# A change to a kernel

A Trainium2 kernel in raw Bass. Each change is traced through the code before it is run; then its result is given, and at the end why.

## The inputs

From the reference program:

~~~python
D_MODEL = 1024
BATCH = 1
SEQ = 1024
DEPTH = 2
GRID_W = 64
CTX_LEN = 256
N_MIXERS = 4
EPS = 1e-6
POOL_WINDOWS = (2, 4, 8, 16)
POOL_GROUPS = 4
POOL_GW = D_MODEL // POOL_GROUPS
LRU_WIDTH = D_MODEL
LRU_BLOCKS = 8
LRU_BW = LRU_WIDTH // LRU_BLOCKS
CONV_W = 4
LRU_C = 8.0
HEAD_DIM = 64
N_Q_HEADS = D_MODEL // HEAD_DIM
N_KV_HEADS = 4
Q_BLOCK = 128
ROPE_THETA = 10000.0
GMLP_HALF = 3 * D_MODEL
GMLP_GROUPS = 4
GMLP_GW = GMLP_HALF // GMLP_GROUPS
GMLP_CHUNK = 128
N_EXPERTS = 16
EXPERT_FF = D_MODEL
CAPACITY_FACTOR = 2
kernel_name = 'hybrid_interleaved_diffusion_block'
~~~

The reference program's inputs, by name, type and shape:

~~~text
x: float32 [1, 1024, 1024]
c: float32 [1, 1024]
ctx: float32 [1, 256, 1024]
c_ctx: float32 [1024]
mod_w: float32 [2, 1024, 6144]
mod_b: float32 [2, 6144]
pool_w: float32 [1, 4, 256, 256]
pool_scale: float32 [1, 1024]
lru_w_in: float32 [1, 1024, 2048]
lru_conv_w: float32 [1, 4, 1024]
lru_conv_b: float32 [1, 1024]
lru_wa: float32 [1, 2, 8, 128, 128]
lru_ba: float32 [1, 2, 1024]
lru_wx: float32 [1, 2, 8, 128, 128]
lru_bx: float32 [1, 2, 1024]
lru_lam: float32 [1, 2, 1024]
lru_w_out: float32 [1, 1024, 1024]
attn_w_qkv: float32 [0, 1024, 1536]
attn_q_gain: float32 [0, 64]
attn_k_gain: float32 [0, 64]
attn_w_o: float32 [0, 1024, 1024]
gmlp_w_in: float32 [0, 1024, 6144]
gmlp_ln_g: float32 [0, 3072]
gmlp_ln_b: float32 [0, 3072]
gmlp_w_s: float32 [0, 4, 128, 128]
gmlp_b_s: float32 [0, 4, 128]
gmlp_w_out: float32 [0, 3072, 1024]
moe_router: float32 [2, 1024, 16]
moe_w_gate: float32 [2, 16, 1024, 1024]
moe_w_up: float32 [2, 16, 1024, 1024]
moe_w_down: float32 [2, 16, 1024, 1024]
final_gain: float32 [1024]
~~~

## The kernel

This version passes the check below. Parts that the changes do not touch are left out, as marked.

~~~python
from contextlib import ExitStack, contextmanager
import concourse.bass as bass
from concourse import mybir
P = 128
D = 1024
KC = D // P
N_LAT, N_CTX = 1024, 256
T_LAT, T_CTX = N_LAT // P, N_CTX // P
TOK = N_LAT + N_CTX
EXPERTS = 16
SLOTS_LAT = 2 * N_LAT // EXPERTS
SLOTS_CTX = 2 * N_CTX // EXPERTS
WINDOWS = (2, 4, 8, 16)
EPS = 1e-6
RING = 4
CHUNK = 2048
MOD_BESIDE_POOL = 6
EXP_CHUNKS = 12
LRU_COLS = 11
BANK = 512
# ... lines 21 to 30 left out
ds = bass.ds
V_C, V_CC, V_PS, V_FG, V_LRU = 0, 8, 16, 24, 32
N_VECS = V_LRU + LRU_COLS * KC
class Core:
    def __init__(self, nc, io, stack):
        self.nc, self.io, self.stack = nc, io, stack
        self.stage_sems, self.stale_sems = [], []
        self.chunks = 0
        def sb(name, shape, dt=F32):
            return stack.enter_context(nc.sbuf_tensor(name, shape, dt))
        def lasting(name):
            return stack.enter_context(nc.semaphore(name))
        self.h_lat = nc.dram_tensor("h_lat", [N_LAT, D], F32).ap()
        self.h_ctx = nc.dram_tensor("h_ctx", [N_CTX, D], F32).ap()
        self.x_lat = nc.dram_tensor("x_lat", [N_LAT, D], F32).ap()
        self.x_ctx = nc.dram_tensor("x_ctx", [N_CTX, D], F32).ap()
        self.x_fin = nc.dram_tensor("x_fin", [N_LAT, D], F32).ap()
        self.o_lru = nc.dram_tensor("o_lru", [D, N_LAT], F32).ap()
        self.raw = [sb(f"raw{i}", [P, CHUNK]) for i in range(RING)]
# ... lines 50 to 58 left out
        self.raw_landed = [lasting(f"raw_landed{i}") for i in range(RING)]
# ... lines 60 to 62 left out
        self.chunk_done = lasting("chunk_done")
# ... lines 64 to 79 left out
def wait(eng, sem, value):
    if isinstance(value, int) and value <= 0:
        return
    eng.wait_ge(sem, value)
def landed(core, eng, first, e=0, per=0):
    eng.wait_ge(core.raw_landed[first % RING], e * (16 * per // RING) + 16 * (first // RING + 1))
def load_chunk(core, sp, first, src, dst=None, e=0, per=0):
    sp.wait_ge(core.chunk_done, e * per + (first + 1))
    place = core.raw[first % RING]
    sp.dma_start(place[:] if dst is None else dst(place), src).then_inc(core.raw_landed[first % RING], 16)
def chunk_done(core, eng, first, e=0, per=0):
    eng.wait_ge(core.chunk_done, e * per + (RING + first + 1))
# ... lines 92 to 97 left out
def expert_chunk(io, block, s, e):
    if s < 8:
        w = io["moe_w_up" if s % 2 else "moe_w_gate"][block]
        return w.rearrange("e (k p) f -> p e k f", p=P)[:, ds(e, 1), :, 256 * (s // 2):256 * (s // 2) + 256]
    w = io["moe_w_down"][block]
    return w.rearrange("e (k p) f -> p e k f", p=P)[:, ds(e, 1), 2 * (s - 8):2 * (s - 8) + 2, :]
def load_expert_chunk(core, sp, block, first, s, e=0):
    shape = dict(e=1, k=KC if s < 8 else 2)
    load_chunk(core, sp, first + s, expert_chunk(core.io, block, s, e),
               lambda place: place[:].rearrange("p (e k f) -> p e k f", **shape), e, EXP_CHUNKS)
def setup(core):
    nc, io = core.nc, core.io
    with ExitStack() as st:
        rows = st.enter_context(nc.sbuf_tensor("vec_rows", [N_VECS, P], F32))
# ... lines 112 to 115 left out
        with core.block() as block:
            @block.sync
            def _(sp):
                sp.dma_start(rows[:], io["vecs"]).then_inc(rows_landed, 16)
                sp.dma_start(brows[:], io["mod_b"]).then_inc(rows_landed, 16)
# ... lines 121 to 128 left out
            def _(pe):
                pe.wait_ge(rows_landed, 32)
                pe.wait_ge(made, 3)
                nc.tensor.transpose(turned[:, 0, 0:N_VECS], rows[:], core.ident[0:N_VECS, 0:N_VECS]).then_inc(turned_s, 1)
# ... lines 133 to 143 left out
class Modulation:
    BODY = 2
    def __init__(self, core, block, stack, start=0, strips=6 * D // BANK):
        nc = core.nc
        self.core, self.block, self.start, self.STRIPS = core, block, start, strips
        self.first = core.chunks
        core.chunks += 2 * strips
        self.row_banks = [stack.enter_context(nc.psum_tensor(f"mod{block}_{start}_rows{i}", [P, BANK], F32)) for i in range(2)]
        self.col_bank = stack.enter_context(nc.psum_tensor(f"mod{block}_{start}_cols", [P, BANK], F32))
        self.rows = [stack.enter_context(nc.sbuf_tensor(f"mod{block}_{start}_row{i}", [2, BANK], F32)) for i in range(2)]
# ... lines 154 to 162 left out
    def load(self, sp, between=None):
        w = self.core.io["mod_w"][self.block].rearrange("(h k p) (u m) -> p h k u m", p=P, h=2, m=BANK)
        for e, i in self.strips(self.core.nc.sync):
            for h in range(2):
                load_chunk(self.core, sp, self.first + 2 * i + h, w[:, h, :, ds(e * self.BODY + (self.start + i), 1), :],
                           lambda place: place[:].rearrange("p (k u m) -> p k u m", k=KC // 2, u=1), e, 2 * self.BODY)
            if between and isinstance(e, int) and i == self.BODY - 1:
                between()
    def products(self, pe):
        core, nc = self.core, self.core.nc
        def turn(i, count):
            pe.wait_ge(self.copied, count + 1)
            for c in range(BANK // P):
                last = nc.tensor.matmul(self.col_bank[:, ds(count * 8 + 2 * c, 2)], self.rows[i][:, c * P:(c + 1) * P],
                                        core.ident[0:2, 0:2], start=True, stop=True)
            last.then_inc(self.turned, 1)
        for e, i in self.strips(nc.tensor):
            strip = e * self.BODY + i
            wait(pe, self.copied, strip - 1)
            for h in range(2):
                at = self.first + 2 * i + h
                landed(core, pe, at, e, 2 * self.BODY)
                for k in range(KC // 2):
                    last = nc.tensor.matmul(self.row_banks[i][0:2, :], core.silu_c[:, KC // 2 * h + k, :],
                                            core.raw[at % RING][:, BANK * k:BANK * (k + 1)],
                                            start=h == 0 and k == 0, stop=h == 1 and k == KC // 2 - 1)
                last.then_inc(core.chunk_done, 1)
            if not isinstance(e, int) or strip > 0:
                turn(1 - i, strip - 1)
        turn(self.BODY - 1, self.STRIPS - 1)
    def copy_out(self, act):
        nc = self.core.nc
        for e, i in self.strips(nc.scalar):
            chunk_done(self.core, act, self.first + 2 * i + 1, e, 2 * self.BODY)
            wait(act, self.turned, e * self.BODY + (i - 1))
            nc.scalar.activation(self.rows[i][:], self.row_banks[i][0:2, :], ACT.Copy).then_inc(self.copied, 1)
    def finish(self, dve):
        core, nc = self.core, self.core.nc
# ... lines 201 to 211 left out
def modulation_stage(core, block, x, load, rstd):
    nc = core.nc
    tiles = x.shape[1]
    with ExitStack() as st:
        mod = Modulation(core, block, st)
        squares = st.enter_context(nc.sbuf_tensor("first_squares", [P, D], F32))
        eps = st.enter_context(nc.sbuf_tensor("first_eps", [P, 1], F32))
        x_landed, squared, root, rstd_ready = (core.sem(f"first_{n}") for n in ("x_landed", "squared", "root", "rstd_ready"))
        with core.block() as blk:
            @blk.sync
            def _(sp):
                def load_x():
                    for dst, src in load:
                        sp.dma_start(dst, src).then_inc(x_landed, 16)
                mod.load(sp, between=load_x)
# ... lines 227 to 230 left out
            def _(act):
                mod.copy_out(act)
                act.wait_ge(squared, tiles + 1)
                nc.scalar.activation(rstd, rstd, ACT.Sqrt, bias=eps[:], scale=1.0 / D).then_inc(root, 1)
            @blk.vector
            def _(dve):
                nc.vector.memset(core.unused[:], 0.0).then_inc(core.chunk_done, RING)
                nc.vector.memset(eps[:], EPS).then_inc(squared, 1)
                dve.wait_ge(x_landed, 16 * len(load))
                for t in range(tiles):
                    dve.wait_ge(squared, t + 1)
                    nc.vector.tensor_tensor_reduce(squares[:], x[:, t, :], x[:, t, :], 1.0, 0.0, ALU.mult, ALU.add,
                                                   accum_out=rstd[:, t:t + 1]).then_inc(squared, 1)
                mod.finish(dve)
                dve.wait_ge(root, 1)
                nc.vector.reciprocal(rstd, rstd).then_inc(rstd_ready, 1)
def broadcast_rows(core, name, wanted):
    nc = core.nc
    with ExitStack() as st:
# ... lines 250 to 254 left out
        with core.block() as blk:
# ... lines 256 to 269 left out
                                                start=True, stop=True)
                    last.then_inc(spread_ready, 1)
            @blk.scalar
            def _(act):
                for i, (row, _) in enumerate(wanted):
# ... lines 275 to 281 stand in the diff
    with ExitStack() as st:
        junk = st.enter_context(nc.sbuf_tensor(f"{name}_squares", [P, D], F32))
        ssq = [st.enter_context(nc.sbuf_tensor(f"{name}_ssq{i}", [P, 1], F32)) for i in range(2)]
        inverse = [st.enter_context(nc.sbuf_tensor(f"{name}_inverse{i}", [P, 1], F32)) for i in range(2)]
        eps = st.enter_context(nc.sbuf_tensor(f"{name}_eps", [P, 1], F32))
        h = [st.enter_context(nc.sbuf_tensor(f"{name}_h{i}", [P, D], F32)) for i in range(2)]
        turned = [st.enter_context(nc.psum_tensor(f"{name}_turned{i}", [P, 4, P], F32)) for i in range(4)]
        if router:
            w_router, logits = router
# ... lines 291 to 295 left out
        stored0, stored1, seeded, routed = (
            core.sem(f"{name}_{n}") if router else None for n in ("stored0", "stored1", "seeded", "routed"))
        stored = (stored0, stored1)
        copies = 2 if split else 1
        LAST = (tiles // 2 - 1, streams - 1, 1)
        def steps(engine):
            for e, stream in pairs(engine, streams):
                for i in range(2):
                    if i == 1:
                        before = (e, stream, 0)
                    elif isinstance(e, int) and e == 0:
                        before = None
                    else:
                        before = (e - 1, 0, 1)
                    yield before, (e, stream, i)
        def x_landed(eng, e):
            if isinstance(e, int) and e == 0:
                eng.wait_ge(first_landed, 16)
            else:
                eng.wait_ge(rest_landed, 16 * (len(load) - 1))
        with core.block() as blk:
            @blk.sync
            def _(sp):
                for n, (dst, src) in enumerate(load):
                    sp.dma_start(dst, src).then_inc(rest_landed if n else first_landed, 16)
                for dst, src in extra:
# ... lines 322 to 327 stand in the diff
                        for i in range(2):
                            sp.wait_ge(h_ready, e * 2 + (i + 1))
                            sp.dma_start(out[:, ds(e * 2 + (i - T_LAT * stream), 1), :], h[i][:].unsqueeze(1))\
                              .then_inc(stored[i], 16)
                    for i in range(2):
                        sp.wait_ge(stored[i], 16 * (tiles // 2))
                if seed:
                    sp.wait_ge(seeded, 16 * len(seed))
            @blk.scalar
            def _(act):
                def root_mean_square(e, i):
                    t = e * 2 + i
                    if load:
# ... lines 341 to 343 left out
                    nc.scalar.activation(junk[:], x[:, ds(t, 1), :].rearrange("p a d -> p (a d)"), ACT.Square,
# ... lines 345 to 347 left out
                def copy_lo(e, stream, i):
                    t = e * 2 + i
                    act.wait_ge(turned_lo, e * 2 + (i + 1))
                    if router:
                        wait(act, routed, e * 2 + (i - 1))
                        nc.scalar.activation(ht[i][:, 0:4, :], turned[2 * i][:], ACT.Copy).then_inc(out_lo, 1)
                    elif split:
                        nc.scalar.activation(split[0][:, 0:4, ds(t * P, P)], turned[2 * i][:], ACT.Copy).then_inc(out_lo, 1)
                        act.wait_ge(turned_hi, e * 2 + (i + 1))
                        nc.scalar.activation(split[0][:, 4:8, ds(t * P, P)], turned[2 * i + 1][:], ACT.Copy)\
                          .then_inc(out_lo, 1)
                    else:
                        nc.scalar.activation(into(0, t, stream), turned[2 * i][:], ACT.Copy).then_inc(out_lo, 1)
                if not known:
                    act.wait_ge(eps_set, 1)
                for before, (e, stream, i) in steps(nc.scalar):
                    if not known:
                        root_mean_square(e, i)
                    if before:
                        copy_lo(*before)
                copy_lo(*LAST)
            @blk.vector
            def _(dve):
                def scale(e, stream, i):
# ... lines 372 to 378 left out
                    if router:
                        wait(dve, stored[i], e * 16)
                    nc.vector.scalar_tensor_tensor(h[i][:], x[:, ds(t, 1), :].rearrange("p a d -> p (a d)"),
                                                   rstd[:, ds(t, 1)] if known else inverse[i][:], rows[:, 2 * stream, :],
                                                   ALU.mult, ALU.mult).then_inc(scaled, 1)
                    dve.wait_ge(scaled, t + 1)
                    nc.vector.tensor_tensor(h[i][:], h[i][:], rows[:, 2 * stream + 1, :], ALU.add).then_inc(h_ready, 1)
                def copy_hi(e, stream, i):
                    t = e * 2 + i
                    dve.wait_ge(turned_hi, e * 2 + (i + 1))
                    if router:
                        wait(dve, routed, e * 2 + (i - 1))
                        nc.vector.tensor_copy(ht[i][:, 4:8, :], turned[2 * i + 1][:]).then_inc(out_hi, 1)
                    elif split:
                        for n in range(2):
                            dve.wait_ge(out_lo, e * 4 + (2 * i + n + 1))
                            nc.vector.tensor_tensor(split[1][:, 4 * n:4 * n + 4, ds(t * P, P)], turned[2 * i + n][:],
                                                    split[0][:, 4 * n:4 * n + 4, ds(t * P, P)].bitcast(F32),
                                                    ALU.subtract).then_inc(out_hi, 1)
                    else:
                        nc.vector.tensor_copy(into(4, t, stream), turned[2 * i + 1][:]).then_inc(out_hi, 1)
                if not known:
                    nc.vector.memset(eps[:], EPS).then_inc(eps_set, 1)
                for before, this in steps(nc.vector):
                    scale(*this)
                    if before:
                        copy_hi(*before)
                copy_hi(*LAST)
            @blk.tensor
            def _(pe):
                def route(e, stream, i):
                    pe.wait_ge(out_lo, e * 2 + (i + 1))
                    pe.wait_ge(out_hi, e * 2 + (i + 1))
                    for k in range(KC):
                        last = nc.tensor.matmul(logits[:, ds((e * 2 + i) * EXPERTS, EXPERTS)], ht[i][:, k, :],
                                                w_router[:, k, :], start=k == 0, stop=k == KC - 1)
                    last.then_inc(routed, 1)
                if extra:
                    pe.wait_ge(extra_landed, 16 * len(extra))
                for before, (e, stream, i) in steps(nc.tensor):
# ... lines 419 to 427 left out
                    if router and before:
                        route(*before)
                if router:
                    route(*LAST)
def choice_stage(core, name, block, logits, streams, beside=None):
    nc = core.nc
    tiles = T_LAT + (T_CTX if streams == 2 else 0)
    rounds = SLOTS_LAT // 8
    with ExitStack() as st:
        def sb(n, shape, dt=F32):
            return st.enter_context(nc.sbuf_tensor(f"{name}_{n}", shape, dt))
        top, total, inv = sb("top", [P, tiles]), sb("total", [P, tiles]), sb("inv", [P, tiles])
        aff = sb("aff", [P, tiles, EXPERTS])
# ... lines 441 to 448 left out
        with core.block() as blk:
            @blk.vector
            def _(dve):
# ... lines 452 to 456 left out
                seen = logits[:, 0:tiles * EXPERTS].rearrange("p (t e) -> p t e", e=EXPERTS)
                nc.vector.memset(wide[:], -1.0)
                chain(nc.vector.tensor_reduce(top[:], seen, AX, ALU.max))
                chain(nc.vector.tensor_tensor(aff[:], seen, top[:].unsqueeze(2).to_broadcast([P, tiles, EXPERTS]),
                                              ALU.subtract))
# ... lines 462 to 464 left out
                ends = [(0, T_LAT, 0)] + ([(T_LAT, tiles, 32)] if streams == 2 else [])
# ... lines 466 to 506 left out
            def _(sp):
                if beside:
                    beside.load(sp)
                for s in range(RING):
                    load_expert_chunk(core, sp, block, core.chunks, s)
def experts_stage(core, name, block, streams, g2_rows, x_lat, x_ctx):
    nc, io = core.nc, core.io
    slots = SLOTS_LAT + (SLOTS_CTX if streams == 2 else 0)
    first = core.chunks
    core.chunks += EXPERTS * EXP_CHUNKS
    PLACES, LEAD = 6, 4
    h_cols = SLOTS_LAT + (2 * SLOTS_CTX if streams == 2 else 0) + SLOTS_LAT
    with ExitStack() as st:
        def sb(n, shape, dt=F32):
            return st.enter_context(nc.sbuf_tensor(f"{name}_{n}", shape, dt))
        def psum(n, banks=1):
            return st.enter_context(nc.psum_tensor(f"{name}_{n}", [P, banks * BANK], F32))
# ... lines 524 to 536 left out
        (hi_done, gathered, gathered_ctx, turned_s, x_hi_done, x_ready, gu_ready, part_done, sum_done, silu_done,
         prod_done, h_hi_done, h_ready, down_done, ctx_part_done, ctx_added, y_ready, scattered, scattered_ctx) = (
            core.sem(f"{name}_{n}") for n in (
                "hi_done", "gathered", "gathered_ctx", "turned", "x_hi_done", "x_ready", "gu_ready", "part_done",
# ... lines 541 to 548 left out
        def place_free(eng, s, e):
            if s < PLACES:
                before = s + EXP_CHUNKS - PLACES
                if before < 8:
                    wait(eng, gu_ready, e * KC)
                else:
                    wait(eng, down_done, e * 4 + (before - 8 + 1 - 4))
# ... lines 556 to 565 left out
        with core.block() as blk:
# ... lines 567 to 594 left out
            def _(pe):
# ... lines 596 to 610 left out
                def gate_up(e):
                    pe.wait_ge(x_ready, e * turns + turns)
                    for j in range(KC):
# ... lines 614 to 616 left out
                        for which in range(2):
                            at = (j // 2 * 2 + which) % PLACES
                            out = gu[j % 2][:, BANK * which:BANK * which + 2 * slots]
# ... lines 620 to 627 left out
                def down(e, r):
                    chunk_done(core, pe, first + 8 + r, e, EXP_CHUNKS)
                    pe.wait_ge(h_ready, e * KC + (2 * r + 2))
                    w = (8 + r) % PLACES
                    for kk in range(2):
# ... lines 633 to 636 left out
                        for c in range(2):
                            cols = slice(D * kk + BANK * c, D * kk + BANK * (c + 1))
                            hi, lo = w_hi[w][:, cols], w_lo[w][:, cols]
                            for n, (a, b) in enumerate(((lat_hi, hi), (lat_hi, lo), (lat_lo, hi))):
                                last = nc.tensor.matmul(y_sum[c][:], a, b, start=k == 0 and n == 0,
                                                        stop=k == KC - 1 and n == 2)
                            if streams == 2:
                                passes = ((ctx_both, hi, 2), (ctx_hi, lo, 1))
                                if k == KC - 1:
                                    passes = passes[::-1]
                                for n, (a, b, rows) in enumerate(passes):
                                    last = nc.tensor.matmul(y_ctx_sum[0:rows * SLOTS_CTX, BANK * c:BANK * (c + 1)], a, b,
# ... lines 649 to 661 left out
            def _(act):
                def weights_hi(s, e):
                    landed(core, act, first + s, e, EXP_CHUNKS)
                    place_free(act, s, e)
                    nc.scalar.activation(w_hi[s % PLACES][:], core.raw[(first + s) % RING][:], ACT.Copy).then_inc(hi_done, 1)
                def tokens_hi(e):
                    for g in range(turns):
                        bank, (ks, cols) = turn_views(g)
                        act.wait_ge(turned_s, e * turns + (g + 1))
                        nc.scalar.activation(x[:, ks, 0, cols], bank, ACT.Copy).then_inc(x_hi_done, 1)
                def context_part(e):
                    act.wait_ge(down_done, e * 4 + 4)
                    wait(act, y_ready, e * (2 * streams))
                    nc.scalar.activation(ctx_part[:], y_ctx_sum[SLOTS_CTX:2 * SLOTS_CTX, :], ACT.Copy)\
# ... lines 676 to 679 left out
                for e, is_last in experts(nc.scalar):
                    for t in range(EXP_CHUNKS):
                        j = t - 1
                        if t == 0 and streams == 2 and (not isinstance(e, int) or e > 0):
                            context_part(e - 1)
                        if 0 <= j < KC:
                            act.wait_ge(gu_ready, e * KC + (j + 1))
                            wait(act, sum_done, e * KC + (j - 1))
                            nc.scalar.activation(part[j % 2][:], gu_view(j, 1), ACT.Copy).then_inc(part_done, 1)
# ... lines 689 to 701 left out
            def _(dve):
                def weights_lo(s, e):
                    dve.wait_ge(hi_done, e * EXP_CHUNKS + (s + 1))
                    nc.vector.tensor_tensor(w_lo[s % PLACES][:], core.raw[(first + s) % RING][:],
                                            w_hi[s % PLACES][:].bitcast(F32), ALU.subtract).then_inc(core.chunk_done, 1)
                def tokens_lo(e):
                    for g in range(turns):
                        bank, (ks, cols) = turn_views(g)
                        dve.wait_ge(x_hi_done, e * turns + (g + 1))
                        nc.vector.tensor_tensor(x[:, ks, 1, cols], bank, x[:, ks, 0, cols].bitcast(F32), ALU.subtract)\
                          .then_inc(x_ready, 1)
                def product(j, e):
# ... lines 714 to 720 left out
                    if streams == 2:
                        nc.vector.tensor_tensor(h[:, j, slots:slots + SLOTS_CTX], prod[j % 2][:, SLOTS_LAT:],
                                                h[:, j, SLOTS_LAT:slots].bitcast(F32), ALU.subtract)
                    nc.vector.tensor_tensor(h[:, j, h_cols - SLOTS_LAT:], prod[j % 2][:, 0:SLOTS_LAT],
                                            h[:, j, 0:SLOTS_LAT].bitcast(F32), ALU.subtract).then_inc(h_ready, 1)
                def results(e):
                    dve.wait_ge(down_done, e * 4 + 4)
                    wait(dve, scattered, e * 16)
                    for c in range(2):
                        cols = slice(BANK * c, BANK * (c + 1))
                        nc.vector.scalar_tensor_tensor(y[:, cols], y_sum[c][:], core.gate_t[:, ds(e, 1)], g2_rows[:, 0, cols],
                                                       ALU.mult, ALU.mult).then_inc(y_ready, 1)
                    if streams == 2:
                        dve.wait_ge(ctx_part_done, e + 1)
                        wait(dve, scattered_ctx, e * 16)
                        for c in range(2):
                            cols = slice(BANK * c, BANK * (c + 1))
# ... lines 738 to 740 left out
                            nc.vector.scalar_tensor_tensor(y_ctx[:, cols], y_ctx[:, cols],
                                                           core.gate_t[0:SLOTS_CTX, ds(e + 32, 1)],
# ... lines 743 to 747 left out
                for e, is_last in experts(nc.vector):
                    for t in range(EXP_CHUNKS):
                        j = t - 1
                        if t == 0 and (not isinstance(e, int) or e > 0):
# ... lines 752 to 765 left out
def padded_place(ht):
    def into(k, t, stream):
        at = t * P + (OFF_CTX - N_LAT if stream else OFF_LAT)
        return ht[:, k:k + 4, ds(at, P)]
    return into
def pool_stage(core, ht, x, gain_rows):
    nc, io = core.nc, core.io
    tiles = T_LAT + T_CTX
    with ExitStack() as st:
        def sb(n, shape, dt=F32):
            return st.enter_context(nc.sbuf_tensor(f"pool_{n}", shape, dt))
# ... lines 777 to 785 left out
        with core.block() as blk:
            @blk.sync
            def _(sp):
                sp.dma_start(weights[:], io["pool_w"][0].rearrange("g (k p) d -> p (g k) d", p=P)).then_inc(loaded, 16)
                sp.dma_start(edge[:], io["edge"].partition_broadcast(P).rearrange("p (g s c) -> p g s c", g=len(WINDOWS), s=2))\
                  .then_inc(loaded, 16)
                mod.load(sp)
# ... lines 793 to 796 left out
            def _(dve):
# ... lines 798 to 803 left out
                for g, w in enumerate(WINDOWS):
                    h = ht[:, 2 * g:2 * g + 2, :]
                    src, reach = h, 0
                    for level in range(g + 1):
# ... lines 808 to 810 left out
                        else:
                            n = 1 << (level - 1)
                            lo = 2 * n
                            chain(nc.vector.tensor_tensor(dst[:, :, lo:PADDED - lo + 1], src[:, :, lo - n:PADDED - lo + 1 - n],
                                                          src[:, :, lo + n:PADDED - lo + 1 + n], ALU.add))
                        src = dst
                    ends = [OFF_LAT, OFF_LAT + N_LAT - PAD, OFF_CTX, OFF_CTX + N_CTX - PAD]
                    for i, at in enumerate(ends):
                        inv = edge[:, g, i % 2, :].unsqueeze(1).to_broadcast([P, 2, PAD])
                        chain(nc.vector.tensor_tensor(edge_mean[:, :, i, :], src[:, :, at:at + PAD], inv, ALU.mult))
                        chain(nc.vector.tensor_tensor(edge_mean[:, :, i, :], edge_mean[:, :, i, :], h[:, :, at:at + PAD],
                                                      ALU.subtract))
                    for at, n in ((OFF_LAT, N_LAT), (OFF_CTX, N_CTX)):
                        chain(nc.vector.scalar_tensor_tensor(h[:, :, at:at + n], src[:, :, at:at + n], 1.0 / w,
                                                             h[:, :, at:at + n], ALU.mult, ALU.subtract))
# ... lines 826 to 828 left out
                for t in range(tiles):
# ... lines 830 to 839 left out
            def _(pe):
                mod.products(pe)
                pe.wait_ge(pooled, len(WINDOWS))
                for t in range(tiles):
                    wait(pe, scaled, 2 * (t - 1))
                    at = t * P + (OFF_CTX - N_LAT if t >= T_LAT else OFF_LAT)
                    for g in range(len(WINDOWS)):
                        for k in range(2):
                            last = nc.tensor.matmul(out[t % 2][g // 2][:, 256 * (g % 2):256 * (g % 2) + 256],
# ... lines 849 to 854 stand in the diff
    core.chunks += KC
    half = KC * P
    unroll = RING
    segments = ((0, BANK), (BANK, BANK), (N_LAT, N_CTX))
    with ExitStack() as st:
        def sb(n, shape, dt=F32):
            return st.enter_context(nc.sbuf_tensor(f"lru_{n}", shape, dt))
# ... lines 862 to 866 left out
        x, x_hi, x_lo = sb("x", [P, TOK]), sb("x_hi", [P, TOK], F32R), sb("x_lo", [P, TOK], F32R)
# ... lines 868 to 875 left out
        (gw_landed0, gw_landed1, hi_done, gw_hi_done, gw_done, par_set, x_ready, y_ready, first_tap, conv, x_hi_done,
         x_split, y_done, gates, g_done, powers, roots, step, summed, stored, o_ready) = (core.sem(f"lru_{n}") for n in (
             "gw_landed0", "gw_landed1", "hi_done", "gw_hi_done", "gw_done", "par_set", "x_ready", "y_ready",
             "first_tap", "conv", "x_hi_done", "x_split", "y_done", "gates", "g_done", "powers", "roots", "step", "summed", "stored",
             "o_ready"))
        gw_landed = (gw_landed0, gw_landed1)
        CONV = 6
        STEPS = 10
        def blocks(engine):
            for i in range(unroll):
                yield 0, i
            with engine.Fori(1, KC // unroll) as e:
                for i in range(unroll):
                    yield e, i
        def before(e, i):
# ... lines 891 to 897 stand in the diff
            @blk.sync
# ... lines 899 to 911 stand in the diff
                with nc.gpsimd.Fori(0, KC) as b:
                    pool.wait_ge(step, b * STEPS + STEPS)
                    nc.gpsimd.tensor_tensor(r[0][:, lat], r[0][:, lat], r[1][:, lat], ALU.add).then_inc(summed, 1)
                    pool.wait_ge(summed, b + 1)
# ... lines 916 to 918 left out
                    pool.dma_start(core.o_lru.rearrange("(b p) t -> p b t", p=P)[:, ds(b, 1), :],
# ... lines 920 to 922 left out
            def _(pe):
                for e, i in blocks(nc.tensor):
                    b = e * unroll + i
                    w = (w_hi[i % 2], w_lo)
                    chunk_done(core, pe, first + i, e, unroll)
                    wait(pe, conv, b * CONV)
# ... lines 929 to 946 left out
                    for g in range(4):
                        for n, (at, size) in enumerate(segments):
                            wait(pe, g_done, b * 12 + (3 * g + n - 2))
                            for m, (gate_w, t) in enumerate(((gw_hi, x_hi), (gw_hi, x_lo), (gw_lo, x_hi))):
# ... lines 951 to 954 left out
            def _(act):
                def weights_hi(e, i):
                    landed(core, act, first + i, e, unroll)
                    wait(act, y_ready, e * unroll + (i - 1))
                    nc.scalar.activation(w_hi[i % 2][:], core.raw[i][:], ACT.Copy).then_inc(hi_done, 1)
                def gate_weights_hi(e, i):
# ... lines 961 to 969 stand in the diff
                    act.wait_ge(par_set, b * 2 + 2)
                    for g in range(4):
                        out = (r[0], r[1], gi[0], gi[1])[g]
                        if g == 1:
                            wait(act, stored, b * 16)
                        for n, (at, size) in enumerate(segments):
                            act.wait_ge(gates, b * 12 + (3 * g + n + 1))
                            nc.scalar.activation(out[:, at:at + size], g_sum[n][:, 0:size], ACT.Sigmoid,
                                                 bias=par[:, 5 + g:6 + g]).then_inc(g_done, 1)
                    act.wait_ge(g_done, b * 12 + 6)
                    for d, m, out in ((0, 0, a), (0, 1, q), (0, 2, r), (1, 0, a), (1, 1, q), (1, 2, r)):
                        if m == 2:
# ... lines 982 to 1013 stand in the diff
                        nc.vector.tensor_tensor(gi[d][:], gi[d][:], x[:], ALU.mult).then_inc(step, 1)
# ... lines 1015 to 1022 stand in the diff
                        dve.wait_ge(step, b * STEPS + (d + 1))
                        nc.vector.tensor_tensor(gi[d][:], gi[d][:], q[d][:], ALU.mult).then_inc(step, 1)
                        done += 1
                        dve.wait_ge(step, b * STEPS + done)
                        turn = slice(None, None, -1) if d else slice(None)
                        c, l = slice(N_LAT, TOK), slice(0, N_LAT)
                        nc.vector.tensor_tensor_scan(r[d][:, c][:, turn], a[d][:, c][:, turn], gi[d][:, c][:, turn], 0.0,
                                                     ALU.mult, ALU.add).then_inc(step, 1)
                        done += 1
                        dve.wait_ge(step, b * STEPS + done)
                        end = N_LAT if d else TOK - 1
                        nc.vector.tensor_tensor_scan(r[d][:, l][:, turn], a[d][:, l][:, turn], gi[d][:, l][:, turn],
                                                     r[d][:, end:end + 1], ALU.mult, ALU.add).then_inc(step, 1)
                        done += 1
                    assert done == STEPS
                for e, i in blocks(nc.vector):
                    b = e * unroll + i
                    par = params[i % 2]
                    wait(dve, roots, e * (2 * unroll) + 2 * (i - 1))
                    nc.vector.tensor_copy(par[:, 0:LRU_COLS], core.vec[:, ds(b * LRU_COLS + V_LRU, LRU_COLS)]).then_inc(par_set, 1)
                    nc.vector.tensor_copy(par[:, LRU_COLS:LRU_COLS + 6], decay[:, ds(b * 6, 6)]).then_inc(par_set, 1)
                    dve.wait_ge(hi_done, b + 1)
                    wait(dve, y_ready, b)
# ... lines 1046 to 1054 stand in the diff
                        for s, (at, size) in enumerate(seqs):
                            lo, hi = at + max(0, -shift), at + size - max(0, shift)
                            if n:
                                dve.wait_ge(conv, b * CONV + (2 * n + s - 1))
# ... lines 1059 to 1064 stand in the diff
def decay_stage(core, decay):
    nc = core.nc
    terms = 9
    lam = core.vec[:, V_LRU:V_LRU + LRU_COLS * KC].rearrange("p (b c) -> p b c", c=LRU_COLS)[:, :, LRU_COLS - 2:]
    with ExitStack() as st:
# ... lines 1070 to 1101 left out
def out_stage(core, x, gain_row, load):
    nc, io = core.nc, core.io
    first = core.chunks
    core.chunks += KC
    with ExitStack() as st:
        hi = [st.enter_context(nc.sbuf_tensor(f"out_hi{i}", [P, KC, D], F32R)) for i in range(2)]
        lo = [st.enter_context(nc.sbuf_tensor(f"out_lo{i}", [P, KC, D], F32R)) for i in range(2)]
        change = st.enter_context(nc.sbuf_tensor("out_change", [P, D], F32))
        sums = [[st.enter_context(nc.psum_tensor(f"out_sums{i}{n}", [P, BANK], F32)) for n in range(2)] for i in range(2)]
        x_landed, hi_done, product, scaled, added = (core.sem(f"out_{n}") for n in (
            "x_landed", "hi_done", "product", "scaled", "added"))
# ... lines 1113 to 1138 stand in the diff
                    wait(dve, added, t)
                    for n in range(2):
                        nc.vector.tensor_tensor(change[:, BANK * n:BANK * n + BANK], sums[t % 2][n][:],
                                                gain_row[:, BANK * n:BANK * n + BANK], ALU.mult).then_inc(scaled, 1)
                    dve.wait_ge(scaled, 2 * t + 2)
                    nc.vector.tensor_tensor(x[:, t, :], x[:, t, :], change[:], ALU.add).then_inc(added, 1)
            @blk.tensor
            def _(pe):
                for t in range(T_LAT):
# ... lines 1148 to 1154 stand in the diff
                                                        w[:, k, BANK * n:BANK * n + BANK],
                                                        start=k == 0 and m == 0, stop=k == KC - 1 and m == 2)
                    last.then_inc(product, 1)
def final_stage(core, src, gain_row, dst):
    nc = core.nc
    with ExitStack() as st:
# ... lines 1161 to 1163 left out
        ssq, rstd, eps = (st.enter_context(nc.sbuf_tensor(f"fin_{n}", [P, c], F32)) for n, c in (
            ("ssq", T_LAT), ("rstd", T_LAT), ("eps", 1)))
# ... lines 1166 to 1168 left out
        with core.block() as blk:
            @blk.sync
            def _(sp):
                for t in range(T_LAT):
                    sp.dma_start(x[:, t, :], src[t * P:t * P + P, :]).then_inc(x_landed[t], 16)
# ... lines 1174 to 1187 left out
            def _(dve):
                nc.vector.memset(eps[:], EPS).then_inc(eps_set, 1)
                for t in range(T_LAT):
                    dve.wait_ge(root, t + 1)
                    nc.vector.reciprocal(rstd[:, t:t + 1], ssq[:, t:t + 1]).then_inc(inverse, 1)
                    dve.wait_ge(inverse, t + 1)
                    nc.vector.scalar_tensor_tensor(y[:, t, :], x[:, t, :], rstd[:, t:t + 1], gain_row, ALU.mult, ALU.mult)\
                      .then_inc(done, 1)
def program(nc, io, out):
    tokens = "(t p) d -> p t d"
    with ExitStack() as st:
        core = Core(nc, io, st)
        setup(core)
        x_in = [io["x"][0], io["ctx"][0]]
        x_dram = [core.x_lat, core.x_ctx]
        spans = [slice(0, T_LAT), slice(T_LAT, T_LAT + T_CTX)]
        with ExitStack() as s0:
            x = s0.enter_context(nc.sbuf_tensor("x0", [P, T_LAT + T_CTX, D], F32))
            rstd = s0.enter_context(nc.sbuf_tensor("rstd0", [P, T_LAT + T_CTX], F32))
            modulation_stage(core, 0, x, [(x[:, spans[s], :], x_in[s].rearrange(tokens, p=P)) for s in range(2)], rstd[:])
            rows = s0.enter_context(nc.sbuf_tensor("rows0", [P, 4, D], F32))
            scales = [(rows[:, 2 * s + n, :], core.mod_col(0, 1 - n, s)) for s in range(2) for n in range(2)]
            broadcast_rows(core, "rows0a", scales)
            with ExitStack() as s1:
                ht = s1.enter_context(nc.sbuf_tensor("ht0", [P, KC, PADDED], F32))
                clear_padding(core, ht)
                norm_stage(core, "norm0a", x, rows, T_LAT + T_CTX, into=padded_place(ht), rstd=rstd)
                gains = s1.enter_context(nc.sbuf_tensor("pool_gain", [P, 2, KC], F32))
                pool_gains(core, gains)
                broadcast_rows(core, "rows0b", [(rows[:, s, :], gains[:, s, :]) for s in range(2)])
                pool_stage(core, ht, x, rows)
            scales = [(rows[:, 2 * s + n, :], core.mod_col(0, 4 - n, s)) for s in range(2) for n in range(2)]
            broadcast_rows(core, "rows0c", scales)
            feed_forward_choice(core, 0, 2, x, rows, [(x_dram[s].rearrange(tokens, p=P), x[:, spans[s], :]) for s in range(2)])
# ... lines 1222 to 1225 left out
        with ExitStack() as s0:
            t_hi = s0.enter_context(nc.sbuf_tensor("t_hi", [P, KC, TOK], F32R))
            t_lo = s0.enter_context(nc.sbuf_tensor("t_lo", [P, KC, TOK], F32R))
            with ExitStack() as s1:
                x = s1.enter_context(nc.sbuf_tensor("x1a", [P, T_LAT + T_CTX, D], F32))
                rows = s1.enter_context(nc.sbuf_tensor("rows1a", [P, 4, D], F32))
                scales = [(rows[:, 2 * s + n, :], core.mod_col(1, 1 - n, s)) for s in range(2) for n in range(2)]
# ... lines 1233 to 1239 stand in the diff
        with ExitStack() as s0:
            x = s0.enter_context(nc.sbuf_tensor("x1b", [P, T_LAT, D], F32))
            rows = s0.enter_context(nc.sbuf_tensor("rows1b", [P, 2, D], F32))
            broadcast_rows(core, "rows1b", [(rows[:, 0, :], core.mod_col(1, 2, 0))])
            out_stage(core, x, rows[:, 0, :], [(x[:], core.x_lat.rearrange(tokens, p=P))])
            broadcast_rows(core, "rows1c", [(rows[:, n, :], core.mod_col(1, 4 - n, 0)) for n in range(2)])
            feed_forward_choice(core, 1, 1, x, rows, [(core.x_fin.rearrange(tokens, p=P), x[:])])
# ... lines 1247 to 1254 left out
def tile_pairs(x, src):
    return [(x[:, 0:2, :], src[:, 0:2, :]), (x[:, 2:T_LAT, :], src[:, 2:T_LAT, :])]
# ... lines 1257 to 1276 left out
def feed_forward_choice(core, block, streams, x, rows, seed):
    nc, io = core.nc, core.io
    with ExitStack() as st:
        w_router = st.enter_context(nc.sbuf_tensor(f"w_router{block}", [P, KC, EXPERTS], F32))
        logits = st.enter_context(nc.psum_tensor(f"logits{block}", [P, BANK], F32))
        norm_stage(core, f"norm{block}b", x, rows, T_LAT + (T_CTX if streams == 2 else 0), router=(w_router, logits),
                   extra=[(w_router[:], io["moe_router"][block].rearrange("(k p) e -> p k e", p=P))], seed=seed)
# ... lines 1284 to 1287 left out
_INS = ("x", "ctx", "vecs", "mod_b", "edge", "mod_w", "pool_w", "lru_w_in", "lru_wa", "lru_wx", "lru_w_out",
        "moe_router", "moe_w_gate", "moe_w_up", "moe_w_down")
def kernel(**inputs):
# ... lines 1291 to 1307 left out
    arrays, io = {}, {}
    for name in _INS:
        a = np.ascontiguousarray(inputs[name])
        arrays[f"in_{name}"] = a
        io[name] = nc.dram_tensor(f"in_{name}", a.shape, mybir.dt.from_np(a.dtype), kind="ExternalInput").ap()
    out = nc.dram_tensor("out_x", (1, N_LAT, D), F32, kind="ExternalOutput").ap()
    program(nc, io, out[0])
    result = run_bass_kernel_spmd(nc, [arrays], core_ids=[0])
    return result.results[0]["out_x"]
~~~

## The check

Each version is built for the chip and then run in the instruction-level simulator with its race detector on. The run must end, and the outputs must be finite and agree with the reference within bounds. A version can fail by a data race, a semaphore race, a deadlock, NaN or inf, wrong values, a read of memory that it has not written, or a refusal by the build. The simulator fills memory that was never written with NaN and refuses most reads of bytes that still belong to an earlier tile. The race detector takes semaphore waits and drains, with what follows from them, as order. Queue order serves between TensorE's matmuls and transposes, except in the row-tile case below; on another engine it does not order a compute instruction's write after an earlier compute instruction's read, whatever the distance. It also counts as data races, when nothing orders them, two engines on one PSUM bank and 32-partition quadrant, reads included; two matmuls from different row tiles of one tiling mode into one bank and quadrant; and two Pool instructions in which different Q7 cores both read or both write the same 16 partitions, the cores being counted from each operand's start partition. A wait on an engine's compute instruction covers its earlier compute instructions. Most reads of SBUF or PSUM bytes last written under another tensor's name are refused, padding included.

## Change 1, to the kernel above

~~~diff
--- before.py
+++ after.py
@@ -275,7 +275,8 @@
                     act.wait_ge(spread_ready, base + i + 1)
                     nc.scalar.activation(row, spread[i % 2][:].rearrange("p n m -> p (n m)"), ACT.Copy)\
                       .then_inc(row_ready, 1)
-def norm_stage(core, name, x, rows, tiles, into=None, split=None, router=None, load=(), extra=(), seed=(), rstd=None):
+def norm_stage(core, name, x, rows, tiles, into=None, split=None, router=None, load=(), extra=(), seed=(), rstd=None,
+               prefetch=None):
     nc = core.nc
     streams = 2 if tiles > T_LAT else 1
     known = rstd is not None
@@ -322,6 +323,8 @@
                     sp.dma_start(dst, src).then_inc(extra_landed, 16)
                 for dst, src in seed:
                     sp.dma_start(dst, src).then_inc(seeded, 16)
+                if prefetch:
+                    prefetch(sp)
                 if router:
                     for e, stream in pairs(nc.sync, streams):
                         out = (core.h_ctx if stream else core.h_lat).rearrange("(t p) d -> p t d", p=P)
@@ -849,6 +852,15 @@
                                                     ht[:, 2 * g + k, at:at + P], weights[:, 2 * g + k, :],
                                                     start=k == 0, stop=k == 1)
                     last.then_inc(product, 1)
+def load_lru_chunk(core, sp, first, e, i):
+    w_in = core.io["lru_w_in"][0].rearrange("(k p) (s b m) -> p s k b m", p=P, s=2, m=P)
+    sp.wait_ge(core.chunk_done, e * RING + (first + i + 1))
+    sp.dma_start(core.raw[(first + i) % RING][:].rearrange("p (s k b m) -> p s k b m", s=2, k=KC, b=1),
+                 w_in[:, :, :, ds(e * RING + i, 1), :]).then_inc(core.raw_landed[(first + i) % RING], 16)
+def load_out_chunk(core, sp, first, c):
+    src = (core.io["lru_w_out"][0] if c < KC // 2 else core.o_lru).rearrange("(k p) d -> p k d", p=P)
+    k = 2 * (c % (KC // 2))
+    load_chunk(core, sp, first + c, src[:, k:k + 2, :], lambda place: place[:].rearrange("p (k d) -> p k d", k=2))
 def lru_stage(core, t_hi, t_lo, decay):
     nc, io = core.nc, core.io
     first = core.chunks
@@ -891,7 +903,6 @@
             return (e, i - 1) if i else (e - 1, unroll - 1)
         def has_before(e, i):
             return not isinstance(e, int) or e * unroll + i > 0
-        w_in = io["lru_w_in"][0].rearrange("(k p) (s b m) -> p s k b m", p=P, s=2, m=P)
         wa = io["lru_wa"][0].rearrange("d b i o -> i d b o")
         wx = io["lru_wx"][0].rearrange("d b i o -> i d b o")
         with core.block() as blk:
@@ -899,13 +910,14 @@
             def _(sp):
                 for e, i in blocks(nc.sync):
                     b = e * unroll + i
-                    sp.wait_ge(core.chunk_done, e * unroll + (first + i + 1))
-                    sp.dma_start(core.raw[i][:].rearrange("p (s k b m) -> p s k b m", s=2, k=KC, b=1),
-                                 w_in[:, :, :, ds(b, 1), :]).then_inc(core.raw_landed[i], 16)
+                    if not isinstance(e, int) or e > 0:
+                        load_lru_chunk(core, sp, first, e, i)
                     wait(sp, gw_done, e * unroll + (i - 1))
                     for s, w in enumerate((wa, wx)):
                         sp.dma_start(gw[i % 2][:, 2 * s:2 * s + 2, :].unsqueeze(2), w[:, :, ds(b, 1), :])\
                           .then_inc(gw_landed[i % 2], 16)
+                for c in range(KC // 2):
+                    load_out_chunk(core, sp, core.chunks, c)
             @blk.gpsimd
             def _(pool):
                 lat = slice(0, N_LAT)
@@ -961,9 +973,11 @@
                     act.wait_ge(gw_landed[i % 2], e * 64 + (32 * (i // 2) + 32))
                     wait(act, gates, (e * unroll + i) * 12)
                     nc.scalar.activation(gw_hi[:], gw[i % 2][:], ACT.Copy).then_inc(gw_hi_done, 1)
-                def gelu_and_gates(e, i, following=None):
+                def gates_and_roots(e, i):
                     b = e * unroll + i
                     par = params[i % 2]
+                    act.wait_ge(conv, b * CONV + CONV)
+                    nc.scalar.activation(x_hi[:], x[:], ACT.Copy).then_inc(x_hi_done, 1)
                     act.wait_ge(y_ready, b + 1)
                     wait(act, o_ready, b)
                     nc.scalar.activation(y[:], y_sum[:], ACT.Gelu_apprx_tanh).then_inc(y_done, 1)
@@ -982,32 +996,27 @@
                             act.wait_ge(powers, b * 6 + (3 * d + 2))
                         nc.scalar.activation(out[d][:], r[d][:], ACT.Tanh if m == 2 else ACT.Exp,
                                              scale=par[:, LRU_COLS + 3 * d + m:LRU_COLS + 3 * d + m + 1]).then_inc(powers, 1)
-                    if following is not None:
-                        gate_weights_hi(*following)
                     for d in range(2):
                         act.wait_ge(step, b * STEPS + (3 + d))
                         nc.scalar.activation(q[d][:], q[d][:], ACT.Sqrt).then_inc(roots, 1)
                 for e, i in blocks(nc.scalar):
                     weights_hi(e, i)
                     if has_before(e, i):
-                        gelu_and_gates(*before(e, i), following=(e, i))
-                    else:
-                        gate_weights_hi(e, i)
+                        gates_and_roots(*before(e, i))
                     b = e * unroll + i
                     act.wait_ge(x_ready, b + 1)
                     act.wait_ge(par_set, b * 2 + 2)
                     par = params[i % 2]
                     nc.scalar.activation(x[:], x_sum[:, 0:TOK], ACT.Identity, scale=par[:, 2:3], bias=par[:, 4:5])\
                       .then_inc(first_tap, 1)
-                    act.wait_ge(conv, b * CONV + CONV)
-                    nc.scalar.activation(x_hi[:], x[:], ACT.Copy).then_inc(x_hi_done, 1)
-                gelu_and_gates(KC // unroll - 1, unroll - 1)
+                    gate_weights_hi(e, i)
+                gates_and_roots(KC // unroll - 1, unroll - 1)
             @blk.vector
             def _(dve):
                 def gate_weights_lo(e, i):
                     dve.wait_ge(gw_hi_done, e * unroll + (i + 1))
                     nc.vector.tensor_tensor(gw_lo[:], gw[i % 2][:], gw_hi[:].bitcast(F32), ALU.subtract).then_inc(gw_done, 1)
-                def states(e, i, following=None):
+                def states(e, i):
                     b = e * unroll + i
                     for d in range(2):
                         dve.wait_ge(g_done, b * 12 + (9 + 3 * d))
@@ -1015,8 +1024,6 @@
                     for d in range(2):
                         dve.wait_ge(powers, b * 6 + (3 * d + 3))
                         nc.vector.scalar_tensor_tensor(q[d][:], q[d][:], 1.0, r[d][:], ALU.add, ALU.mult).then_inc(step, 1)
-                    if following is not None:
-                        gate_weights_lo(*following)
                     done = 4
                     for d in range(2):
                         dve.wait_ge(roots, b * 2 + (d + 1))
@@ -1046,9 +1053,7 @@
                     nc.vector.tensor_tensor(w_lo[:], core.raw[i][:], w_hi[i % 2][:].bitcast(F32), ALU.subtract)\
                       .then_inc(core.chunk_done, 1)
                     if has_before(e, i):
-                        states(*before(e, i), following=(e, i))
-                    else:
-                        gate_weights_lo(e, i)
+                        states(*before(e, i))
                     dve.wait_ge(first_tap, b + 1)
                     seqs = ((0, N_LAT), (N_LAT, N_CTX))
                     for n, (tap, shift) in enumerate(((1, -1), (0, -2), (3, 1))):
@@ -1059,6 +1064,7 @@
                             nc.vector.scalar_tensor_tensor(x[:, lo:hi], x_sum[:, lo + shift:hi + shift],
                                                            par[:, tap:tap + 1], x[:, lo:hi], ALU.mult, ALU.add)\
                               .then_inc(conv, 1)
+                    gate_weights_lo(e, i)
                     dve.wait_ge(x_hi_done, b + 1)
                     nc.vector.tensor_tensor(x_lo[:], x[:], x_hi[:].bitcast(F32), ALU.subtract).then_inc(x_split, 1)
                 states(KC // unroll - 1, unroll - 1)
@@ -1113,26 +1119,25 @@
         with core.block() as blk:
             @blk.sync
             def _(sp):
-                for c in range(KC):
-                    src = (io["lru_w_out"][0] if c % 2 else core.o_lru).rearrange("(k p) d -> p k d", p=P)
-                    load_chunk(core, sp, first + c, src[:, c // 2 * 2:c // 2 * 2 + 2, :],
-                               lambda place: place[:].rearrange("p (k d) -> p k d", k=2))
+                for c in range(KC // 2, KC):
+                    load_out_chunk(core, sp, first, c)
                 for dst, src in load:
                     sp.dma_start(dst, src).then_inc(x_landed, 16)
             @blk.scalar
             def _(act):
                 for c in range(KC):
                     landed(core, act, first + c)
-                    nc.scalar.activation(hi[c % 2][:, c // 2 * 2:c // 2 * 2 + 2, :],
+                    which, k = 1 - c // (KC // 2), 2 * (c % (KC // 2))
+                    nc.scalar.activation(hi[which][:, k:k + 2, :],
                                          core.raw[(first + c) % RING][:].rearrange("p (k d) -> p k d", k=2), ACT.Copy)\
                       .then_inc(hi_done, 1)
             @blk.vector
             def _(dve):
                 for c in range(KC):
                     dve.wait_ge(hi_done, c + 1)
-                    ks = slice(c // 2 * 2, c // 2 * 2 + 2)
-                    nc.vector.tensor_tensor(lo[c % 2][:, ks, :], core.raw[(first + c) % RING][:].rearrange("p (k d) -> p k d", k=2),
-                                            hi[c % 2][:, ks, :].bitcast(F32), ALU.subtract).then_inc(core.chunk_done, 1)
+                    which, k = 1 - c // (KC // 2), 2 * (c % (KC // 2))
+                    nc.vector.tensor_tensor(lo[which][:, k:k + 2, :], core.raw[(first + c) % RING][:].rearrange("p (k d) -> p k d", k=2),
+                                            hi[which][:, k:k + 2, :].bitcast(F32), ALU.subtract).then_inc(core.chunk_done, 1)
                 dve.wait_ge(x_landed, 16 * len(load))
                 for t in range(T_LAT):
                     dve.wait_ge(product, t + 1)
@@ -1148,7 +1153,7 @@
                     wait(pe, scaled, 2 * (t - 1))
                     for k in range(KC):
                         if t == 0 and k % 2 == 0:
-                            chunk_done(core, pe, first + k + 1)
+                            chunk_done(core, pe, first + KC // 2 + k // 2)
                         for m, (o, w) in enumerate(((hi[0], hi[1]), (hi[0], lo[1]), (lo[0], hi[1]))):
                             for n in range(2):
                                 last = nc.tensor.matmul(sums[t % 2][n][:], o[:, k, t * P:t * P + P],
@@ -1233,7 +1238,8 @@
                 broadcast_rows(core, "rows1a", scales)
                 norm_stage(core, "norm1a", x, rows, T_LAT + T_CTX, split=(t_hi, t_lo),
                            load=tile_pairs(x, x_dram[0].rearrange(tokens, p=P))
-                           + [(x[:, spans[1], :], x_dram[1].rearrange(tokens, p=P))])
+                           + [(x[:, spans[1], :], x_dram[1].rearrange(tokens, p=P))],
+                           prefetch=lambda sp: [load_lru_chunk(core, sp, core.chunks, 0, i) for i in range(RING)])
             decay = s0.enter_context(nc.sbuf_tensor("decay", [P, 6 * KC], F32))
             decay_stage(core, decay)
             lru_stage(core, t_hi, t_lo, decay)
~~~

### Trace

1. The hunks in order.
 - `norm_stage` gains a `prefetch=None` parameter. Its sync block calls `prefetch(sp)` after the `load`, `extra` and `seed` DMAs.
 - New `load_lru_chunk` and `load_out_chunk` touch `raw`, `raw_landed` and `chunk_done`.
 - `lru_stage` sync: the local `w_in` goes, chunks of trip e=0 are no longer loaded, and four out-projection chunks are added at the end.
 - ACT: `gelu_and_gates` becomes `gates_and_roots`. The `x_hi` copy moves to its head, and `gate_weights_hi` moves after the first tap.
 - DVE: `gate_weights_lo` moves out of `states` to a place after the convolution.
 - `out_stage`: chunks 0-3 are weights and 4-7 are `o_lru`; indices of `hi`, `lo` and the PE wait change.
 - `program`: norm1a passes a lambda that loads four LRU chunks.

2. Do the lambda and the LRU stage number the same chunks? The lambda evaluates `core.chunks` while norm1a is being traced. `lru_stage` later takes `first = core.chunks`. Printed increments sit in `Modulation`, `experts_stage`, `lru_stage` and `out_stage`; `decay_stage` between the two has left-out lines, but is not handed a chunk number in its signature. Chunks so far come in 2*strips and 192, and the passing code loaded `core.raw[i]`, which the new `raw[(first + i) % RING]` equals when `first` is a multiple of 4. ACT still reads `core.raw[i]`. Taking full strip counts, 24 and 192 are multiples of 4, and even a split 6 plus 18 strips gives 12 and 36. The passing code paired `landed(core, act, first + i)` on `raw_landed[(first+i)%RING]` with an increment on `raw_landed[i]`, so the multiple of four is forced.

3. Can a prefetch overwrite a `raw` place still being read? The write waits `chunk_done >= first + i + 1`. Four units are seeded, so this means first+i-3 chunks consumed, through chunk first+i-4, the previous holder of that place. The increment in the experts stage is on DVE's `weights_lo`, after `wait_ge(hi_done, ...)`, so both readers are covered. All block-0 expert chunks are consumed before norm1a, so SP is not held. `raw` and the landing semaphores are made once in `Core`, hence bytes and names survive the stages between.

4. Landing counts: ACT waits `e*16 + 16*(first//RING + 1)`. For e=0 the prefetch supplies the 16 on each semaphore. For e=1 `load_lru_chunk` waits `chunk_done >= 4 + first + i + 1`, LRU chunk i consumed, then adds 16. `if not isinstance(e, int) or e > 0` skips only the unrolled trip. Each chunk is loaded exactly once, and the next increment is ordered after the previous wait through `hi_done` and `chunk_done`. The destination view is 2*8*1*128 = 2048 elements, the place's width.

5. Out chunks on the LRU sync queue: `core.chunks` is first+8 after `core.chunks += KC`, the value `out_stage` will take. Chunk c waits first+8+c+1, LRU chunk 4+c consumed. DVE's last `w_lo` meets c=3. None of c=0..3 touches `o_lru`; they read `lru_w_out`. `o_lru` is loaded only in `out_stage`, after the LRU block, as in the version that passes its own order of loads; the Pool queue's final wait is in left-out lines and untouched.

6. Does the LRU reorder close a cycle? Block b on ACT: `weights_hi(b)`, `gates_and_roots(b-1)`, first tap, `gate_weights_hi(b)`. On DVE: par, `w_lo(b)`, `states(b-1)`, conv, `gate_weights_lo(b)`, wait `x_hi_done >= b+1`, `x_lo(b)`.
 - b=0: ACT makes w_hi, first tap, gw_hi, then `weights_hi(1)`, which waits `y_ready >= 0`. Then it waits `conv >= 6`, which DVE supplies before waiting for `x_hi_done >= 1`. ACT copies; DVE proceeds with x_lo.
 - b=4 (e=1, i=0): before ACT's `x_hi(4)` stands `weights_hi(5)`, needing `y_ready >= 4`, blocks 0-3, and chunk 5, whose load needs LRU chunk 1 consumed. SP reaches that load after `gw_done >= 3`, then after it wants `gw_done >= 4`. None needs x_lo(4).
 - b=7: the tail `gates_and_roots(1, 3)` waits `conv >= 48`, then gives `x_hi_done = 8`.
 No cycle appears on these queues.

7. Could `gate_weights_lo(b)` or PE be stuck? It waits `gw_hi_done >= b+1`, issued by ACT right after first tap b. That ACT copy waits `gates >= 12b`, already met because `gates_and_roots(b-1)` waited up to 12(b-1)+12. PE's x product for b needs `w_lo(b)` (DVE, before `states`) and `conv >= 6b`. PE lines 929-946 are left out; what they may await, y_done, gw_done, x_hi_done or x_split, is produced without any later PE block.

8. Is any order lost by the moves? Taking each tensor:
 - `x`: first tap b overwrites it. Reader `x_hi(b-1)` is on ACT itself, where queue order does not suffice. The chain runs through `x_hi_done`, DVE's `x_split`, PE's gates, and ACT's `gates` wait. DVE's `gi * x` are steps 1 and 2; ACT waited step >= 3 before Sqrt. Ordered.
 - `x_hi`: writing b follows ACT's wait for all 12 gates of b-1, so PE's reads are over; DVE's read of it precedes `x_split`.
 - `x_lo`: DVE writes after `x_hi_done`, which follows those same gates.
 - `gw_hi`: guarded by `gates`. `gw_lo`: guarded through `gw_hi_done`, set after it.
 - `gw[i%2]`: SP reloads at `gw_done >= b-1`, after both readers of block b-2.
 - `params`: DVE rewrites at roots 2(b-1), past Tanh and Exp of b-2.

9. PSUM neighbours: the Trainium skill's PSUM page counts two engines on one bank and quadrant as a collision, reads included. The moved copies (`x_hi`, `gw_hi`, `gw_lo`) read and write SBUF. ACT's `x_sum` read still precedes DVE's by `first_tap`, and PE's next write still awaits `conv`. Gelu on `y_sum` remains after `y_ready`. No new pair meets.

10. `states` lost an instruction in its middle. The following scan steps still wait `roots` and `step` explicitly; `done = 4` still counts two products plus two combinations. The ten steps are unchanged, so Pool's `b*STEPS + STEPS` holds.

11. `out_stage`: c=0 gives which=1, k=0; c=3 gives 1, k=6; c=4 gives 0, k=0; c=7 gives 0, k=6. PE uses `o` from index 0 and `w` from index 1, so roles match. Each view is two k rows of 1024, 2048 elements. PE waits for chunk first+4+k//2: at k=0 the value is RING+first+5, so chunks 0-4 are split; at k=6 chunk 7. `hi[1]` and `lo[1]` are complete by the first wait. SP's c=4 needs out chunk 0 consumed by DVE, which does not wait on x. No stall; the `x` load simply follows.

12. Space and arity: no buffer or semaphore is added, and other `norm_stage` calls use keywords, leaving `prefetch` None. ACT's Copy into fp32r and DVE subtracts are the old operands in new places.

13. Weighing: nothing found fails. The riskiest new access is `load_out_chunk` overwriting `raw` during the LRU stage, closed by `sp.wait_ge(core.chunk_done, e * per + (first + 1))`; next is the late `x_hi` copy, closed by `act.wait_ge(conv, b * CONV + CONV)` and the gates chain. The remaining doubt lies in the unseen PE waits. The forecast is a pass.

Verdict before the run: it passes the check (chance of passing: 88 in 100).

### Result

The version passed the check.

## Why change 1 passed

A near version deadlocked:

~~~text
DeadlockException: Deadlock detected!
simulate(): machine quiescent with 7 timeline(s) still parked — deadlock:
  Core 0: SP waits for DVE, DVE waits for ACT, ACT waits for SP.
  The program has branches, so an instruction said to be still to come may never run.
  Core 0: SP is stuck at I-5124 (DMACopy, kernel.py:917): lru_gw_done (Sem208) is 4 and must be >= 5. DVE I-7176 (TensorTensor, kernel.py:1018) would add 1, but comes 25 instructions after I-7130, where DVE is stuck; 3 more instructions would add to it.
[cut]
~~~

From that version to this one:

~~~diff
--- before.py
+++ after.py
@@ -911,5 +911,5 @@
                 for e, i in blocks(nc.sync):
                     b = e * unroll + i
-                    if not isinstance(e, int):
+                    if not isinstance(e, int) or e > 0:
                         load_lru_chunk(core, sp, first, e, i)
                     wait(sp, gw_done, e * unroll + (i - 1))
~~~

The place most easily broken is the hand-over between the prefetch and `lru_stage`. The lambda supplies chunks 0 to 3, so the LRU sync queue must supply exactly chunks 4 to 7. `blocks` yields int 0 for the first trip. It then opens `engine.Fori(1, KC // unroll)`, which is `Fori(1, 2)`, a single trip. The printed code does not show what a one-trip loop yields. `if not isinstance(e, int) or e > 0` loads in that trip whether `e` is a loop variable or the plain int 1.

The near version tested only `not isinstance(e, int)`. Its message fits an int 1, with every `load_lru_chunk` of the second trip skipped. SP then passes b=4 and b=5 and stops at b=6, where `wait(sp, gw_done, e * unroll + (i - 1))` asks for 5 while the count is 4. The instruction said to add 1, plus three more, are the `gate_weights_lo` of blocks 4 to 7. ACT likely waits in `weights_hi(1, 0)` for `raw_landed` of chunk 4, and DVE likely at `x_hi_done` 4. SP's next increment there is out chunk 0's, behind SP's own wait.

The rule comes from the code: each landing wait needs one load.

On a chip. No chip run of this version is shown, and a pass in the simulator leaves that open.

The trace in hindsight. The forecast was right. Step 4 decided it: it counts each chunk as loaded exactly once and quotes the condition. It does not ask what `e` is in a one-trip loop, which is why `or e > 0` matters.

One slip: step 2's "a split 6 plus 18 strips" does not fit, since a modulation has 6*1024/512 = 12 strips; 6 plus 6 gives 12 chunks each, still a multiple of 4.

Steps 5 and 7 rested on left-out Pool and PE lines. The pass settles those doubts for the simulator only. Step 6's trip values (`y_ready` 4, `gw_done` 3, `conv` 48) recount correctly.

To carry over. When a first trip's loads move to an earlier stage, check that the guard left behind still loads every later trip, including a loop of one trip whose index may be a plain int.
